# A change to a kernel

A Trainium2 kernel in raw Bass. Each change is traced through the code before it is run; then its result is given, and at the end why.

## The inputs

From the reference program:

~~~python
D_MODEL = 1024
BATCH = 1
SEQ = 512
DEPTH = 2
N_MIXERS = 2
PLE_DIM = 256
D_FF = 4 * D_MODEL
EPS = 1e-6
HG_KDIM = 128
HG_HEADS = D_MODEL // HG_KDIM
HG_VDIM = D_MODEL // HG_HEADS
HG_QK = HG_HEADS * HG_KDIM
HG_V = HG_HEADS * HG_VDIM
HG_CHUNK = 64
N_HGRN = (DEPTH + 1) // 2
MLA_HEADS = 16
MLA_Q_RANK = 384
MLA_KV_RANK = 256
MLA_NOPE = 128
MLA_ROPE = 64
MLA_V = 128
ROPE_BASE = 10000.0
Q_BLOCK = 128
N_MLA = DEPTH // 2
DEPTH_2 = 1
N_MEM = 256
MIX_WIDTH = D_MODEL
DA_WIDTH = MIX_WIDTH // 2
CV_WIDTH = MIX_WIDTH - DA_WIDTH
DA_HEADS = 4
DA_VDIM = DA_WIDTH // DA_HEADS
DA_QKDIM = DA_VDIM // 2
ROT_DIM = DA_QKDIM // 4
ROPE_THETA = 500000.0
CV_KERNEL = 31
X_HEADS = 4
X_HEAD_DIM = D_MODEL // X_HEADS
D_FF_2 = 2816
FFN_KERNEL = 3
Q_COLS = DA_HEADS * 2 * DA_QKDIM
K_COLS = DA_HEADS * 2 * DA_QKDIM
V_COLS = DA_HEADS * DA_VDIM
CV_COLS = 2 * CV_WIDTH
IN_COLS = Q_COLS + K_COLS + V_COLS + CV_COLS
_drawn_inputs = setup_inputs
def setup_inputs(seed=0):
    out = dict(first_inputs(seed))
    for name, value in second_inputs(seed + 1).items():
        if name != "x":
            out[name + "_2"] = value
    return out
def setup_inputs(seed=0):
    import zlib
    import numpy as np
    out = dict(_drawn_inputs(seed))
    spreads = {}
    factors = {'mla_q_norm': 7.23,
     'norm_mix_g_2': 8.0,
     'lam_q1_2': 8.0,
     'lam_k1_2': 8.0,
     'lam_q2_2': 8.0,
     'lam_k2_2': 8.0,
     'subln_g_2': 8.0,
     'cv_dw_b_2': 8.0,
     'cv_ln_g_2': 8.0,
     'cv_ln_b_2': 8.0,
     'norm_cross_g_2': 8.0,
     'norm_mem_g_2': 8.0,
     'norm_ffn_g_2': 8.0,
     'norm_final_g_2': 2.857}
    for name, (base, spread) in spreads.items():
        noise = np.random.default_rng([zlib.crc32(name.encode()), seed]).standard_normal(out[name].shape)
        drawn = base * np.exp(spread * noise) if base else spread * noise
        out[name] = __import__('jax').numpy.asarray(drawn.astype(out[name].dtype))
    for name, factor in factors.items():
        out[name] = (out[name] * factor).astype(out[name].dtype)
    return out
~~~

## The kernel

This version passes the check below. Parts that the changes do not touch are left out, as marked.

~~~python
from contextlib import ExitStack
import numpy as np
import concourse.bass as bass
from concourse import mybir
F32 = mybir.dt.float32
FR = mybir.dt.float32r
I32 = mybir.dt.int32
ALU = mybir.AluOpType
ACT = mybir.ActivationFunctionType
AX = mybir.AxisListType.X
MUL, ADD, SUB = ALU.mult, ALU.add, ALU.subtract
T = 512
TWO_PI = 6.283185307179586
# ... lines 14 to 17 left out
PI_LO = 3.1415925
LAM_INIT = 0.2
def cols(*spans):
    return tuple(spans)
def plan():
    out = []
    k8 = tuple(range(8))
    def tile8(name, layer, c0, ks=k8):
        out.append((name, layer, ks, cols((c0, 128))))
# ... lines 27 to 52 left out
    def values(quad):
        out.append(("mla_w_ukv", 0, (0, 1), tuple((256 * h + 128, 128) for h in range(4 * quad, 4 * quad + 4))))
    values(0)
    rope(0)
    for pair in range(8):
# ... lines 58 to 60 left out
        if pair in (2, 4, 6):
            values(pair // 2)
        if pair < 7:
            rope(pair + 1)
        if pair in (3, 7):
            for o in range(8):
                tile8("mla_w_o", 0, 128 * o, tuple(range(8 * (pair // 4), 8 * (pair // 4) + 8)))
    mlp_ple(1)
    for i in range(4):
        tile8("w_in_2", 0, 1536 + 128 * i)
# ... lines 71 to 83 stand in the diff
    for o in range(8):
        tile8("w_cq_2", 0, 128 * o)
    for o in range(8):
        tile8("w_co_2", 0, 128 * o)
    for g in range(3):
        ks = tuple(range(8 * g, min(8 * g + 8, 22)))
        for i in ks:
            tile8("w_up_2", 0, 128 * i)
            tile8("w_up_2", 0, 2816 + 128 * i)
# ... lines 93 to 95 left out
VECS = [
    ("pre_mix_norm", 16), ("post_mix_norm", 16), ("pre_mlp_norm", 16), ("post_mlp_norm", 16),
    ("ple_norm", 16), ("hg_lb_logits", 24), ("hg_o_norm", 8), ("mla_q_norm", 3), ("mla_kv_norm", 2),
    ("norm_mix_g_2", 8), ("norm_cross_g_2", 8), ("norm_mem_g_2", 8), ("norm_ffn_g_2", 8),
    ("norm_final_g_2", 8), ("subln_g_2", 1), ("cv_dw_b_2", 4), ("cv_ln_g_2", 4), ("cv_ln_b_2", 4),
    ("cv_dw_w_2", 124), ("ffn_dw_w_2", 132), ("lam_q1_2", 64), ("lam_k1_2", 64), ("lam_q2_2", 64),
    ("lam_k2_2", 64),
]
VOFF = {}
_o = 0
for _n, _w in VECS:
# ... lines 107 to 114 stand in the diff
    COFF[_n] = _o
    _o += _w
NCONST = _o
NRES = COFF["scan_f"]
def consts():
    c = np.zeros((128, NCONST), np.float32)
# ... lines 121 to 138 left out
    col = part("col")
# ... lines 140 to 148 left out
class Queue:
    def __init__(self, sem):
        self.sem, self.count, self.ops, self.seen = sem, 0, [], {}
    def wait(self, tokens):
        need = {}
        for t in tokens:
            if t is None:
                continue
            s, v = t
            if self.seen.get(s.name, 0) < v:
                self.seen[s.name] = v
                need[s.name] = (s, v)
        for s, v in need.values():
            self.ops.append((lambda e, s=s, v=v: e.wait_ge(s, v), None))
    def add(self, fn, tokens=(), signal=True):
        self.wait(tokens)
        if signal:
            self.count += 1
        self.ops.append((fn, (self.sem, 1) if signal else None))
        return (self.sem, self.count)
# ... lines 169 to 174 left out
    def last(self):
        return (self.sem, self.count) if self.count else None
# ... lines 177 to 183 left out
        self.ap, self.free = ap, ()
def build(nc, xT, pT, memT, pos, pos2, vec, cst, ws, out):
    PLAN = plan()
    with ExitStack() as ctx:
        def sem(name):
            return ctx.enter_context(nc.semaphore(name))
        def sb(name, shape, dt=F32, st=ctx):
            return st.enter_context(nc.sbuf_tensor(name, shape, dt))
        P, A, V, G, S = (Queue(sem("q_" + n)) for n in ("pe", "act", "dve", "pool", "sp"))
# ... lines 193 to 195 left out
        def release(b, *tokens):
            b.free = tokens
            banks.append(b)
        tables = [None]
        def act(o, i, func, *w, bias=0.0, scale=1.0, accum=None):
            if func in (ACT.Exp, ACT.Ln) and tables[0] != "nle":
                A.add(lambda e: e.preload_act_table_set("natural_log_exp_and_others"), (), signal=False)
                tables[0] = "nle"
            elif func in (ACT.Sigmoid, ACT.Silu, ACT.Sin):
                tables[0] = func
            if accum is None:
                return A.add(lambda e: e.activation(o, i, func, bias=bias, scale=scale), w)
            return A.add(lambda e: e.activation(o, i, func, bias=bias, scale=scale, accum_out=accum), w)
        def tt(o, a, b, op, *w):
            return V.add(lambda e: e.tensor_tensor(o, a, b, op), w)
        def ts(o, a, s1, s2, op0, op1, *w):
            if op1 is None:
                return V.add(lambda e: e.tensor_scalar(o, a, s1, None, op0), w)
            return V.add(lambda e: e.tensor_scalar(o, a, s1, s2, op0, op1), w)
        def stt(o, a, s, b, op0, op1, *w):
            return V.add(lambda e: e.scalar_tensor_tensor(o, a, s, b, op0, op1), w)
        def vcopy(o, a, *w):
            return V.add(lambda e: e.tensor_copy(o, a), w)
        def mm(o, l, r, start, stop, *w, skip=False):
            return P.add(lambda e: e.matmul(o, l, r, start=start, stop=stop, skip_group_check=skip), w, signal=False)
        def transpose(o, i, *w):
            return P.add(lambda e: e.transpose(o, i, ident), w, signal=False)
        def split(src, H, L, *w):
# ... lines 224 to 234 stand in the diff
        rs = [sb(f"rs{i}", [128, T]) for i in range(2)]
        lam = sb("lam", [128, 8])
        def cc(n, a=0, b=None):
            return cs[:, COFF[n] + a:COFF[n] + (dict(CONSTS)[n] if b is None else b)]
        def vv(n, a, b=None):
            return vs[:, VOFF[n] + a:VOFF[n] + (a + 1 if b is None else b)]
        ident, ones, eps = cc("ident"), cc("ones"), cc("col", 4, 5)
        def load(dst, src, name):
# ... lines 243 to 249 stand in the diff
            def __init__(self):
                self.n = 0
                self.raw_free = [None] * NR
                self.used = [None] * NW
                self.held = [False] * NW
            def get(self, name, layer, ks, spans):
                n = self.n
                assert PLAN[n] == (name, layer, ks, spans), (n, PLAN[n], name, layer, ks, spans)
                self.n += 1
                w = len(ks) * sum(c for _, c in spans)
# ... lines 260 to 262 left out
                S.wait([self.raw_free[r]])
                S.add(lambda e: e.dma_start(raw[r][:, 0:w], ws[n, :, 0:w]).then_inc(s_raw[r], 16), signal=False)
# ... lines 265 to 273 left out
            def done(self, s, token):
# ... lines 275 to 280 left out
        K8 = tuple(range(8))
        def fm(o, w, c0, m, src, first=True, last=True, wait=()):
            H, L, ready, _ = w
            n = len(src)
            for k, (sH, sL, tk) in enumerate(src):
                lh, ll = H[:, k, c0:c0 + m], L[:, k, c0:c0 + m]
                mm(o, lh, sH, first and k == 0, False, ready, *tk, *(wait if k == 0 else ()))
                mm(o, lh, sL, False, False)
                mm(o, ll, sH, False, last and k == n - 1)
        def linear(name, layer, c0, src, ks=K8, m=128, w=None):
            w = w or W.get(name, layer, ks, ((c0, m),))
            b = bank()
            fm(b.ap[0:m, 0:src[0][0].shape[-1]], w, 0, m, src, wait=b.free)
            t = P.mark()
            W.done(w[3], t)
            return b, t
        class Linears:
# ... lines 298 to 309 stand in the diff
                    W.done(w[3], t)
                return [(b, t) for b in self.bs]
            def run(self, src):
                for k in range(8):
                    self.step(k, *src[k])
                return self.end()
        def tokens_major(chunks, src, ntok):
            bs = [bank() for _ in range(ntok)]
            nk = 0
            for c, key in enumerate(chunks):
                w = W.get(*key)
                H, L, ready, slot = w
                for tile in range(ntok):
                    tk = slice(128 * tile, 128 * tile + 128)
                    for k in range(len(key[2])):
                        sH, sL, t = src[nk + k]
# ... lines 326 to 329 left out
                last = P.mark()
                W.done(slot, last)
            return bs, last
        rs_n = [0]
        rs_free = [(), ()]
        def rstd(b, t, dim, n=T):
            i = rs_n[0] % 2
            rs_n[0] += 1
            a = act(rs[i][:, 0:n], b.ap[:, 0:n], ACT.Ln, t, t_cs, *rs_free[i], bias=eps, scale=1.0 / dim)
            release(b, a)
            a = act(rs[i][:, 0:n], rs[i][:, 0:n], ACT.Exp, a, scale=-0.5)
            return rs[i][:, 0:n], a, i
        sq, sums = sb("sq", [128, T]), sb("sums", [128, T])
        sq_free, sums_free = [None], [None]
        class Stat:
            def __init__(self, n=T):
                self.n, self.k, self.t = n, 0, None
            def square(self, x, *tk):
                s, q = sums[:, 0:self.n], sq[:, 0:self.n]
                if self.k == 0:
                    a = self.t = act(s, x, ACT.Square, *tk, sums_free[0])
                else:
                    a = act(q, x, ACT.Square, *tk, sq_free[0])
                    self.t = sq_free[0] = tt(s, s, q, ADD, a, self.t)
                self.k += 1
                return a
            def end(self):
                b = bank()
                mm(b.ap[:, 0:self.n], ones, sums[:, 0:self.n], True, True, self.t, t_cs, *b.free)
                t = sums_free[0] = P.mark()
                return b, t
        def sum_squares(tiles, n=T):
            return squares(tiles, n).end()
        def squares(tiles, n=T):
            st_ = Stat(n)
# ... lines 365 to 367 left out
        tmp = [sb(f"tmp{i}", [128, T]) for i in range(2)]
        tmp_free = [(), ()]
# ... lines 370 to 374 left out
        def normed(tiles, gain, dim, dH, dL, free, n=T, stat=None):
            b, t = stat.end() if stat else sum_squares(tiles, n)
            r, tr, ri = rstd(b, t, dim, n)
            res = []
            for k, (x, tk) in enumerate(tiles):
                tm, i = temp()
                v = stt(tm[:, 0:n], x, gain(k), r, MUL, MUL, tr, t_vs, *tk, *tmp_free[i])
                a, l = split(tm[:, 0:n], dH[:, k, :], dL[:, k, :], v, *free)
                tmp_free[i] = (a, l)
                res.append((dH[:, k, :], dL[:, k, :], (a, l)))
            rs_free[ri] = (v,)
            return res
# ... lines 387 to 389 left out
        def add_normed(F, F_t, stat, gain, pre, sums, free=()):
            r, tr, ri = rstd(*stat, 1024)
            src, sums_t = [], []
            for k in range(9):
# ... lines 394 to 401 left out
                if k > 0:
                    j, v2, a = old
# ... lines 404 to 413 left out
        def sum_tiles(F, F_t, toks):
            v = tt(F[:, 0:4, :], F[:, 0:4, :], F[:, 4:8, :], ADD, *toks)
            v = tt(F[:, 0:2, :], F[:, 0:2, :], F[:, 2:4, :], ADD, v)
            v = tt(F[:, 0, :], F[:, 0, :], F[:, 1, :], ADD, v)
            b = bank()
            mm(b.ap[:, :], ones, F[:, 0, :], True, True, v, t_cs, *b.free)
            t = P.mark()
            for k in range(8):
                F_t[k] = (t,)
            return b, t
# ... lines 424 to 437 left out
        def fence():
            ts_ = [q.last() for q in (P, A, V)]
            for q in (P, A, V):
                q.wait(ts_)
        F_new = [()] * 8
        a_t = []
        stat = Stat()
# ... lines 445 to 449 left out
        with ExitStack() as st:
            def s(name, shape, dt=F32):
                return sb("g_" + name, shape, dt, st)
            lb, olb, lt = s("lb", [128, 8]), s("olb", [128, 8]), s("lt", [128, 4, 8])
            lg = [vv("hg_lb_logits", 8 * i, 8 * i + 8) for i in range(3)]
            v = tt(lt[:, 3, :], lg[0], lg[1], ALU.max, t_vs)
            v = tt(lt[:, 3, :], lt[:, 3, :], lg[2], ALU.max, v)
            for i in range(3):
                v1 = tt(lt[:, i, :], lg[i], lt[:, 3, :], SUB, v)
            a = act(lt[:, 0:3, :], lt[:, 0:3, :], ACT.Exp, v1)
            v = tt(lt[:, 3, :], lt[:, 0, :], lt[:, 1, :], ADD, a)
            v = tt(lt[:, 3, :], lt[:, 3, :], lt[:, 2, :], ADD, v)
# ... lines 462 to 473 stand in the diff
                                              for n in ("f", "k", "G", "qd", "ki", "ke", "kT", "Ab"))
            dec = [s(f"dec{d}", [128, 8]) for d in range(2)]
            St = [s(f"St{d}", [128, 7, 128]) for d in range(2)]
            for d in range(2):
                t_zero = V.add(lambda e, x=Ab[d]: e.memset(x[:, :], 0.0))
            vt_free = ()
            qs_free, sg_free = [(), ()], [(), ()]
            f_free, gate_free, ab_free, kt_free, st_free = ([()] * 2 for _ in range(5))
            y_t = [None] * 8
# ... lines 483 to 486 left out
            def project(head, part):
# ... lines 488 to 502 left out
                else:
# ... lines 504 to 506 left out
                    tm, ti = temp()
# ... lines 508 to 511 left out
            def project_v(head):
                nonlocal vt_t, vt_free
                if head % 4 == 0:
# ... lines 515 to 520 left out
                    for i, b in enumerate(bs):
                        d = act(Vt[:, i, :], b.ap[:, :], ACT.Copy, t, *vt_free, *([t_rc0] if head == 0 else []),
                                scale=rc0[:, i:i + 1])
                        vt_t.append(d)
                        release(b, d)
            def gates(head):
# ... lines 527 to 529 left out
                for d in range(2):
# ... lines 531 to 534 left out
                    if d == 0:
                        t_G = V.add(lambda e: e.tensor_tensor_scan(G_[0][:, :], scan[:, 0, :], f_[0][:, :], 0.0, MUL, ADD),
                                    [a, t_sc, *fr])
                        last = slice(63, 512, 64)
                    else:
                        t_G = V.add(lambda e: e.tensor_tensor_scan(G_[1][:, ::-1], scan[:, 1, ::-1], f_[1][:, ::-1],
                                                                   0.0, MUL, ADD), [a, t_sc, *fr])
                        last = slice(0, 512, 64)
# ... lines 543 to 558 left out
            def recur(head, res):
# ... lines 560 to 562 left out
                for d in range(2):
                    t_qd, t_ki, t_ke, t_dec = res[d]
                    b = bank()
                    for n in range(4):
                        transpose(b.ap[:, 128 * n:128 * n + 128], ke[d][:, 128 * n:128 * n + 128], t_ke, t_cs, *b.free)
                    t_kT = act(kT[d][:, :], b.ap[:, :], ACT.Copy, P.mark(), *kt_free[d])
                    release(b, t_kT)
                    b = bank()
# ... lines 571 to 577 stand in the diff
                    release(b, t_A)
                    order = list(range(8)) if d == 0 else list(range(7, -1, -1))
                    ub = [bank(), bank()]
                    t_u = [None, None]
                    for half in range(2):
                        js = [j for j in range(7) if order[j] % 2 == half]
# ... lines 584 to 603 left out
            def outputs(head, tok_):
# ... lines 605 to 626 left out
                tm, ti = temp()
                a = act(tm[:, :], ob.ap[:, :], ACT.Copy, t_o, *tmp_free[ti])
                release(ob, a)
                st_ = Stat()
                st_.square(tm[:, :], a)
                return tm, ti, st_
            def out_normed(head, tok_):
                tm, ti, st_ = tok_
# ... lines 635 to 638 left out
                r, tr, ri = rstd(b, t, 128)
# ... lines 640 to 650 left out
            lin = None
            for head in range(8):
# ... lines 653 to 655 left out
                else:
                    lin = Linears([("hg_w_out", 0, 128 * o) for o in range(3)])
# ... lines 658 to 673 left out
            pend = lin.end()
            rs_free[ri0] = (V.last(),)
            fence()
        def out_group(F, F_t, name, layer, src, ks, first, last, pend=None, mid=None):
            st_ = Stat() if last else None
            for o in range(8):
                b, t = pend.pop(0) if pend else linear(name, layer, 128 * o, src, ks)
                into(F, F_t, o, b, t, first)
                if mid and o == 4:
                    mid()
# ... lines 684 to 694 stand in the diff
                if pre:
                    a = act(aH[:, o, :], h[:, o, :], ACT.Copy, v, *free, scale=pre(o))
                    l = stt(aL[:, o, :], h[:, o, :], pre(o), aH[:, o, :].bitcast(F32), MUL, SUB, a, *free)
                    res.append((aH[:, o, :], aL[:, o, :], (a, l)))
                    a = st_.square(h[:, o, :], v)
                    h_t[o] = (v, a)
            return res, st_
        def p_load(layer):
            S.wait([*tmp_free[0], *tmp_free[1]])
            return [load(tmp[k][:, :], pT[layer, :, k, :], f"d_p{layer}{k}") for k in range(2)]
# ... lines 705 to 710 left out
        def mlp_ple(layer, F, F_t, stat, tables, pre_next, keys_next):
            with ExitStack() as st:
# ... lines 713 to 716 left out
                def embed(j, half):
# ... lines 718 to 720 left out
                    for i in (2 * half, 2 * half + 1):
                        b = bank()
                        fm(b.ap[:, :], w, 128 * i, 128, p_in, wait=b.free)
# ... lines 724 to 734 left out
                stat = stat.end()
                embed(0, 1)
                p_done = P.last()
                lin = Linears([("w_mlp_in", layer, 128 * i) for i in range(3)])
                x_t, sums_t = add_normed(F, F_t, stat, lambda k: vv("post_mix_norm", 8 * layer + k),
# ... lines 740 to 744 left out
                pend = lin.run(x_t)
                r, tr, ri = rstd(*sum_tiles(F, F_t, sums_t), 1024)
                for g in range(4):
                    u_t = []
                    for i in range(8):
# ... lines 750 to 754 left out
                        v2 = tt(q_[j][:, :], r_[j][:, :], r_[j][:, :], MUL, v, *q_free[j])
# ... lines 756 to 787 left out
        def rope_tables(C, Sn, posb, posf, wk, inv, sign, pos_dram, name, toks):
            S.wait([V.last(), A.last()])
# ... lines 790 to 811 left out
        def softmax(b, n, t, Pd, stat, scale, *free, neg=None):
            v = V.add(lambda e: e.tensor_reduce(stat[:, 0:1], b.ap[:, 0:n], AX, ALU.max), [t, *free])
            v = ts(stat[:, 0:1], stat[:, 0:1], -scale if neg is None else neg, None, MUL, None, v)
            a = act(Pd, b.ap[:, 0:n], ACT.Exp, v, *free, bias=stat[:, 0:1], scale=scale, accum=stat[:, 1:2])
            release(b, a)
            return V.add(lambda e: e.reciprocal(stat[:, 2:3], stat[:, 1:2]), [a])
        C, Sn = sb("C", [128, T]), sb("Sn", [128, T])
        f_mem = ExitStack()
        F = sb("F", [128, 8, T], F32, f_mem)
        F_t = list(F_new)
# ... lines 822 to 828 left out
        stat = out_group(F, F_t, "hg_w_out", 0, y_t, K8, True, True, pend, lambda: p_split(p_t))
        a_t, pend, sums_t = mlp_ple(0, F, F_t, stat, make_tables(0, pos, "d_pos"), lambda k: vv("pre_mix_norm", 8 + k),
                                    [("mla_w_in", 0, 128 * i) for i in (3, 4, 0)])
        with ExitStack() as st:
            def s(name, shape, dt=F32):
                return sb("m_" + name, shape, dt, st)
# ... lines 835 to 890 left out
            def rope_in(hd):
                w = W.get("mla_w_uq", 0, (0, 1, 2), ((192 * hd + 128, 64), (192 * hd + 320, 64)))
                b = bank()
                fm(b.ap[:, :], w, 0, 128, cq_t, wait=b.free)
# ... lines 895 to 913 left out
            def heads_in(hd):
# ... lines 915 to 919 left out
                for n, dH, dL, src in (("q", qnH, qnL, cq_t), ("k", knH, knL, kv_t)):
                    b = bank()
                    fm(b.ap[:, :], ws_[n], 128 * i, 128, src, wait=b.free)
# ... lines 923 to 952 left out
            def turned(hd, ready):
                i = hd % 2
                tk = []
                for kt in range(4):
                    b = bank()
                    for n in range(4):
                        transpose(b.ap[:, 128 * n:128 * n + 128], Pb[i][:, n, 128 * kt:128 * kt + 128], ready[n], *b.free)
                    x = split(b.ap[:, :], PH[:, kt, :], PL[:, kt, :], P.mark(), *p_free)
                    release(b, *x)
                    tk.append(x)
                Pb_free[i] = (P.mark(),)
                return tk
            def values(hd, tk):
                nonlocal v_free, p_free
                b = bank()
                vc = slice(128 * (hd % 4), 128 * (hd % 4) + 128)
                for kt in range(4):
                    mm(b.ap[:, :], VH[:, kt, vc], PH[:, kt, :], kt == 0, False, *tk[kt], *ws_["v"], *b.free)
                    mm(b.ap[:, :], VH[:, kt, vc], PL[:, kt, :], False, False)
                    mm(b.ap[:, :], VL[:, kt, vc], PH[:, kt, :], False, kt == 3)
                t = P.mark()
                p_free = (t,)
                if hd % 4 == 3:
                    v_free = (t,)
                x = split(b.ap[:, :], uH[:, hd % 8, :], uL[:, hd % 8, :], t, *o_free)
                release(b, *x)
                o_t[hd % 8] = (uH[:, hd % 8, :], uL[:, hd % 8, :], x)
# ... lines 980 to 982 left out
            F_t = [tuple(mem_t)] * 8
            rotate(rope_in(0))
            sc = scores(0, heads_in(0))
            for hd in range(16):
                ahead = hd % 8 != 7
                turn = hd % 2 == 0 and hd < 14
                nxt = heads_in(hd + 1) if ahead else None
                rope = rope_in(hd + 2) if turn else None
                tk = turned(hd, sc)
                if ahead:
                    sc = scores(hd + 1, nxt)
# ... lines 994 to 996 left out
                if hd == 7:
                    out_group(F, F_t, "mla_w_o", 0, o_t, K8, True, False)
                    o_free = (P.mark(),)
                    sc = scores(8, heads_in(8))
                if hd % 4 == 3 and hd < 15:
                    values_in(hd // 4 + 1)
            p_t = p_load(1)
            mix_stat = out_group(F, F_t, "mla_w_o", 0, o_t, tuple(range(8, 16)), False, True, mid=lambda: p_split(p_t, P.last()))
# ... lines 1005 to 1030 stand in the diff
                b1, t1 = pend.pop(0) if pend else linear("w_in_2", 0, 1536 + 128 * i, a_t)
                b2, t2 = pend.pop(0) if pend else linear("w_in_2", 0, 2048 + 128 * i, a_t)
                tm, ti = temp()
                v = tt(tm[:, :], b2.ap[:, :], r, MUL, t2, tr, *tmp_free[ti])
                release(b2, v)
                a = act(tm[:, :], tm[:, :], ACT.Sigmoid, v)
                v = tt(cp[:, i, 32:544], b1.ap[:, :], r, MUL, t1)
                release(b1, v)
                v = tt(cp[:, i, 32:544], cp[:, i, 32:544], tm[:, :], MUL, v, a)
# ... lines 1040 to 1060 stand in the diff
            for n, b in enumerate(bs):
                a = act(VH[:, n, :], b.ap[:, :], ACT.Copy, t, t_rc, scale=rc[:, n:n + 1])
# ... lines 1063 to 1073 stand in the diff
                b, t = linear("w_in_2", 0, c0, a_t)
                tm, ti = temp()
                v = tt(tm[:, :], b.ap[:, :], r, MUL, t, *tmp_free[ti])
                release(b, v)
                b = bank()
                mm(b.ap[:, :], cc("perm_d"), tm[:, :], True, True, v, *b.free)
                t = P.mark()
                tm2, ti2 = temp()
                v2 = tt(tm2[:, :], b.ap[:, :], Sn[:, :], MUL, t, t_S, *tmp_free[ti2])
                release(b, v2)
                v = tt(tm[:, :], tm[:, :], C[:, :], MUL, t, t_C)
                v = tt(tm[:, :], tm[:, :], tm2[:, :], ADD, v, v2)
                tmp_free[ti2] = (v,)
                x = split(tm[:, :], dH, dL, v, *free)
                tmp_free[ti] = x
# ... lines 1089 to 1097 stand in the diff
                done = []
# ... lines 1099 to 1118 stand in the diff
                qk_free = (t,)
                return done
            def turned(done):
                nonlocal Pb_free
                tk = []
                for kt in range(4):
                    b = bank()
                    for n in range(kt, 4):
                        transpose(b.ap[:, 128 * n:128 * n + 128],
                                  Pc[0][:, P_at[n] + 128 * kt:P_at[n] + 128 * kt + 128], done[n], *b.free)
                    x = split(b.ap[:, 128 * kt:512], PH[:, kt, 128 * kt:512], PL[:, kt, 128 * kt:512], P.mark(), *p_free)
                    release(b, *x)
                    tk.append(x)
                Pb_free = (P.mark(), done[-1])
                return tk
            def values(hd, tk):
# ... lines 1135 to 1137 left out
                for kt in range(4):
                    c = slice(128 * kt, 512)
                    mm(b.ap[:, c], VH[:, kt, vc], PH[:, kt, c], kt == 0, False, *tk[kt], *V_t, *b.free, skip=True)
                    mm(b.ap[:, c], VH[:, kt, vc], PL[:, kt, c], False, False, skip=True)
                    mm(b.ap[:, c], VL[:, kt, vc], PH[:, kt, c], False, kt == 3, skip=True)
                t = P.mark()
                p_free = (t,)
# ... lines 1145 to 1151 stand in the diff
                v = stt(tm[:, :], tm[:, :], lam[:, 5:6], r2, MUL, MUL, tr2, t, t_sub)
                rs_free[ri2] = (v,)
                x = split(tm[:, :], uH[:, hd, :], uL[:, hd, :], v)
# ... lines 1155 to 1168 stand in the diff
            t = P.mark()
# ... lines 1170 to 1206 stand in the diff
            rc = s("rc", [128, 3, 4])
            v = columns(r, tr, rc[:, 0, :])
            rs_free[ri] = (P.last(),)
            t_rc = ts(rc[:, 1, :], rc[:, 0, :], 1.0 / 16, None, MUL, None, v)
            t_rc = ts(rc[:, 2, :], rc[:, 0, :], -1.0 / 16, None, MUL, None, v)
            y_done = P.last()
            V_t = []
            for half in range(2):
                bs, t = tokens_major([("w_ckv_2", 0, (2 * kk, 2 * kk + 1), ((1024 + 512 * half, 512),))
# ... lines 1216 to 1221 left out
            qH, qL = ([s(f"{n}{i}", [128, 2, T], FR) for i in range(2)] for n in ("qH", "qL"))
# ... lines 1223 to 1229 left out
            q_free, Pb_free = [(), ()], [m_t[7][2], m_t[7][2]]
# ... lines 1231 to 1270 left out
            def head_values(hd, tk):
                nonlocal p_free
                for d in range(2):
# ... lines 1274 to 1284 left out
                    o_t.append((oh, ol, x))
                p_free = (t,)
            sc = head_scores(0, head_in(0))
            for hd in range(4):
                nxt = head_in(hd + 1) if hd < 3 else None
                tk = head_turned(hd, sc)
                if hd < 3:
                    sc = head_scores(hd + 1, nxt)
                head_values(hd, tk)
# ... lines 1294 to 1299 stand in the diff
            F = s("F", [128, 8, T])
            rf, trf, rif = rstd(*stat_h, 1024)
            xb = [s(f"xb{i}", [128, T]) for i in range(2)]
            xb_free = [(), ()]
            cb = [[s(f"cb{i}{j}", [128, T]) for j in range(2)] for i in range(2)]
            cb_free = [[(), ()], [(), ()]]
            u_free = ()
            for g in range(3):
                ks = tuple(range(8 * g, min(8 * g + 8, 22)))
# ... lines 1309 to 1332 left out
            st_ = Stat()
# ... lines 1334 to 1339 left out
            r, tr, ri = rstd(*st_.end(), 1024)
            s_out = sem("d_out")
            for k in range(8):
                v = stt(F[:, k, :], h[:, k, :], vv("norm_final_g_2", k), r, MUL, MUL, tr, t_vs, *h_t[k])
                S.wait([v])
                S.add(lambda e, k=k: e.dma_start(out[:, k, :], F[:, k, :]).then_inc(s_out, 16), signal=False)
            S.wait([(s_out, 128)])
# ... lines 1347 to 1349 left out
        def _(e):
            S.emit(e)
        @block.gpsimd
        def _(e):
            G.emit(e)
        @block.scalar
        def _(e):
            A.emit(e)
        @block.vector
        def _(e):
            V.emit(e)
        @block.tensor
        def _(e):
# ... lines 1363 to 1370 left out
    vec = np.zeros((128, NVEC), np.float32)
# ... lines 1372 to 1383 left out
    for i, (name, layer, ks, spans) in enumerate(pl):
# ... lines 1385 to 1398 left out
def kernel(**inputs):
# ... lines 1400 to 1403 left out
    for name, a in _pack(inputs).items():
        arrays[f"in_{name}"] = a
        args.append(nc.dram_tensor(f"in_{name}", a.shape, mybir.dt.from_np(a.dtype), kind="ExternalInput").ap())
    args.append(nc.dram_tensor("out_0", (128, 8, T), F32, kind="ExternalOutput").ap())
# ... lines 1408 to 1411 left out
~~~

## The check

Each version is built for the chip and then run in the instruction-level simulator with its race detector on. The run must end, and the outputs must be finite and agree with the reference within bounds. A version can fail by a data race, a semaphore race, a deadlock, NaN or inf, wrong values, a read of memory that it has not written, or a refusal by the build. The simulator fills memory that was never written with NaN and refuses most reads of bytes that still belong to an earlier tile. The race detector takes semaphore waits and drains, with what follows from them, as order. Queue order serves between TensorE's matmuls and transposes, except in the row-tile case below; on another engine it does not order a compute instruction's write after an earlier compute instruction's read, whatever the distance. It also counts as data races, when nothing orders them, two engines on one PSUM bank and 32-partition quadrant, reads included; two matmuls from different row tiles of one tiling mode into one bank and quadrant; and two Pool instructions in which different Q7 cores both read or both write the same 16 partitions, the cores being counted from each operand's start partition. A wait on an engine's compute instruction covers its earlier compute instructions. Most reads of SBUF or PSUM bytes last written under another tensor's name are refused, padding included.

## Change 1, to the kernel above

~~~diff
--- before.py
+++ after.py
@@ -71,13 +71,16 @@
         tile8("w_in_2", 0, 2048 + 128 * i)
     for kk in range(4):
         out.append(("w_in_2", 0, (2 * kk, 2 * kk + 1), cols((1024, 512))))
+    tile8("w_in_2", 0, 0)
+    tile8("w_in_2", 0, 512)
     for h in range(4):
-        tile8("w_in_2", 0, 128 * h)
-        tile8("w_in_2", 0, 512 + 128 * h)
+        if h < 3:
+            tile8("w_in_2", 0, 128 * h + 128)
+            tile8("w_in_2", 0, 512 + 128 * h + 128)
+        tile8("w_ckv_2", 0, 256 * h)
+        tile8("w_ckv_2", 0, 256 * h + 128)
     for o in range(8):
         tile8("w_out_2", 0, 128 * o)
-    for o in range(8):
-        tile8("w_ckv_2", 0, 128 * o)
     for half in range(2):
         for kk in range(4):
             out.append(("w_ckv_2", 0, (2 * kk, 2 * kk + 1), cols((1024 + 512 * half, 512))))
@@ -107,8 +110,10 @@
     VOFF[_n] = _o
     _o += _w
 NVEC = _o
+VRES = VOFF["lam_q1_2"]
 CONSTS = [("ident", 128), ("ones", 128), ("perm_m", 128), ("perm_d", 128), ("dup", 128), ("dup_sw", 128),
-          ("neg", 128), ("mask_f", 128), ("mask_b", 128), ("col", 8), ("scan_f", 512), ("scan_b", 512)]
+          ("neg", 128), ("col", 8), ("scan_f", 512), ("scan_b", 512), ("mask_f", 128),
+          ("mask_b", 128)]
 COFF = {}
 _o = 0
 for _n, _w in CONSTS:
@@ -224,11 +229,11 @@
             a = act(H, src, ACT.Copy, *w)
             return a, tt(L, src, H.bitcast(F32), SUB, a, *w)
         cs = sb("cs", [128, NRES])
-        vs = sb("vs", [128, NVEC])
+        vs = sb("vs", [128, VRES])
         h = sb("h", [128, 8, T])
         aH, aL = sb("aH", [128, 8, T], FR), sb("aL", [128, 8, T], FR)
         uH, uL = sb("uH", [128, 8, T], FR), sb("uL", [128, 8, T], FR)
-        NR, NW = 3, 3
+        NR, NW = 2, 3
         raw = [sb(f"raw{i}", [128, 1024]) for i in range(NR)]
         wH = [sb(f"wH{i}", [128, 1024], FR) for i in range(NW)]
         wL = [sb(f"wL{i}", [128, 1024], FR) for i in range(NW)]
@@ -243,7 +248,7 @@
             s = sem(name)
             S.add(lambda e: e.dma_start(dst, src).then_inc(s, 16), signal=False)
             return (s, 16)
-        t_vs = load(vs[:, :], vec, "d_vs")
+        t_vs = load(vs[:, :], vec[:, 0:VRES], "d_vs")
         t_x = [load(h[:, 0:2, :], xT[:, 0:2, :], "d_x0")]
         s_raw = [sem(f"d_raw{i}") for i in range(NR)]
         class Weights:
@@ -298,12 +303,13 @@
             def __init__(self, keys):
                 self.ws = [W.get(name, layer, K8, ((c0, 128),)) for name, layer, c0 in keys]
                 self.bs = [bank() for _ in keys]
-            def step(self, k, sH, sL, tk):
+            def step(self, k, sH, sL, tk, last=None):
+                last = k == 7 if last is None else last
                 for w, b in zip(self.ws, self.bs):
                     H, L, ready, _ = w
                     mm(b.ap[:, :], H[:, k, :], sH, k == 0, False, ready, *tk, *(b.free if k == 0 else ()))
                     mm(b.ap[:, :], H[:, k, :], sL, False, False)
-                    mm(b.ap[:, :], L[:, k, :], sH, False, k == 7)
+                    mm(b.ap[:, :], L[:, k, :], sH, False, last)
             def end(self):
                 t = P.mark()
                 for w in self.ws:
@@ -462,12 +468,22 @@
             v = V.add(lambda e: e.reciprocal(lt[:, 1, :], lt[:, 3, :]), [v])
             v = tt(lb[:, :], lt[:, 0, :], lt[:, 1, :], MUL, v)
             t_lb = ts(olb[:, :], lb[:, :], -1.0, 1.0, MUL, ADD, v)
+            lv, lp = s("lv", [128, 4, 64]), s("lp", [128, 2, 64])
+            t_lv = load(lv[:, :, :], vec[:, VRES:NVEC].rearrange("p (a b) -> p a b", a=4), "d_lam")
+            v = tt(lp[:, :, :], lv[:, 0:4:2, :], lv[:, 1:4:2, :], MUL, t_lv)
+            v = V.add(lambda e: e.tensor_reduce(lam[:, 0:2], lp[:, :, :], AX, ADD), [v])
+            a = act(lam[:, 2:4], lam[:, 0:2], ACT.Exp, v)
+            v = tt(lam[:, 4:5], lam[:, 3:4], lam[:, 2:3], SUB, a)
+            t_lam = ts(lam[:, 4:5], lam[:, 4:5], -LAM_INIT, None, ADD, None, v)
+            t_sub = ts(lam[:, 5:6], vv("subln_g_2", 0), 1.0 - LAM_INIT, None, MUL, None, t_vs)
             Vt = s("Vt", [128, 4, 512])
             rc0 = s("rc0", [128, 4])
             As = s("As", [128, T])
             as_free = ()
-            scan = s("scan", [128, 2, T])
-            t_sc = load(scan[:, :, :], cst[:, NRES:NCONST].rearrange("p (d t) -> p d t", d=2), "d_scan")
+            hc = s("hc", [128, NCONST - NRES])
+            t_sc = load(hc[:, :], cst[:, NRES:NCONST], "d_scan")
+            scan = hc[:, 0:2 * T].rearrange("p (d t) -> p d t", d=2)
+            mask = hc[:, 2 * T:].rearrange("p (d j) -> p d j", d=2)
             qs = [s(f"qs{i}", [128, T]) for i in range(2)]
             sg = [s(f"sg{i}", [128, T]) for i in range(2)]
             f_, k_, G_, qd, ki, ke, kT, Ab = ([s(f"{n}{d}", [128, T]) for d in range(2)]
@@ -571,7 +587,7 @@
                     for n in range(4):
                         c = slice(128 * n, 128 * n + 128)
                         mm(b.ap[:, c], ki[d][:, c], qd[d][:, c], True, True, t_ki, t_qd, *b.free)
-                    m3 = cc("mask_f" if d == 0 else "mask_b").bitcast(I32).unsqueeze(1).to_broadcast([128, 4, 128])
+                    m3 = mask[:, d, :].bitcast(I32).unsqueeze(1).to_broadcast([128, 4, 128])
                     t_A = V.add(lambda e, o=Ab[d][:, :].rearrange("p (n j) -> p n j", j=128), m=m3,
                                 x=b.ap[:, :].rearrange("p (n j) -> p n j", j=128):
                                 e.copy_predicated(o, m, x), [P.mark(), t_zero, *ab_free[d]])
@@ -684,11 +700,11 @@
                 if last:
                     st_.square(F[:, o, :], *F_t[o])
             return st_
-        def residual(name, layer, src, ks, pre, free):
+        def residual(name, layer, src, ks, pre, free, pend=None):
             st_ = Stat() if pre else None
             res = []
             for o in range(8):
-                b, t = linear(name, layer, 128 * o, src, ks)
+                b, t = pend.pop(0) if pend else linear(name, layer, 128 * o, src, ks)
                 v = tt(h[:, o, :], h[:, o, :], b.ap[:, :], ADD, t, *h_t[o])
                 release(b, v)
                 h_t[o] = (v,)
@@ -1005,26 +1021,26 @@
             fence()
         a_t, pend, sums_t = mlp_ple(1, F, F_t, mix_stat, make_tables(2, pos2, "d_pos2"), lambda k: vv("norm_mix_g_2", k),
                                     [("w_in_2", 0, c) for c in (1536, 2048, 1664)])
+        M = 256
+        b_sums = sum_tiles(F, F_t, sums_t)
+        f_mem.close()
+        x_mem = ExitStack()
+        kF = sb("x_kF", [128, 8, M], F32, x_mem)
+        mH, mL = sb("x_mH", [128, 8, M], FR, x_mem), sb("x_mL", [128, 8, M], FR, x_mem)
+        xk_t = []
         with ExitStack() as st:
             def s(name, shape, dt=F32):
                 return sb("d_" + name, shape, dt, st)
-            v = tt(tmp[0][:, 0:64], vv("lam_q1_2", 0, 64), vv("lam_k1_2", 0, 64), MUL, t_vs, *tmp_free[0])
-            v2 = tt(tmp[0][:, 64:128], vv("lam_q2_2", 0, 64), vv("lam_k2_2", 0, 64), MUL, t_vs)
-            v = V.add(lambda e: e.tensor_reduce(lam[:, 0:2], tmp[0][:, 0:128].rearrange("p (a b) -> p a b", a=2),
-                                                AX, ADD), [v, v2])
-            tmp_free[0] = (v,)
-            a = act(lam[:, 2:4], lam[:, 0:2], ACT.Exp, v)
-            v = tt(lam[:, 4:5], lam[:, 3:4], lam[:, 2:3], SUB, a)
-            t_lam = ts(lam[:, 4:5], lam[:, 4:5], -LAM_INIT, None, ADD, None, v)
-            t_sub = ts(lam[:, 5:6], vv("subln_g_2", 0), 1.0 - LAM_INIT, None, MUL, None, t_vs)
+            fence()
+            before = [q.last() for q in (P, A, V)]
             t_C, t_S = rope_t
-            Pc = [s(f"P{i}", [128, 1280]) for i in range(2)]
+            Pc = [s("P0", [128, 1280]), s("P1", [128, 1024])]
             P_at = [0, 128, 384, 768]
             cp = s("cp", [128, 4, 544])
             acc = s("acc", [128, 4, T])
             rc = s("rc", [128, 4])
             v0 = V.add(lambda e: e.memset(cp[:, :, 0:32], 0.0))
-            r, tr, ri = rstd(*sum_tiles(F, F_t, sums_t), 1024)
+            r, tr, ri = rstd(*b_sums, 1024)
             t_rc = columns(r, tr, rc[:, :])
             c_t = []
             for i in range(4):
@@ -1040,21 +1056,36 @@
                 tmp_free[ti] = (v,)
                 c_t.append(v)
             conv_t = list(c_t)
+            def operands(i, k):
+                return acc[:, i, :], cp[:, i, 2 + k:2 + k + 512], vv("cv_dw_w_2", 31 * i + k)
             def taps():
-                for i in range(4):
-                    for k in range(31):
-                        wk = vv("cv_dw_w_2", 31 * i + k)
-                        x = cp[:, i, 2 + k:2 + k + 512]
-                        if k == 0:
-                            conv_t[i] = ts(acc[:, i, :], x, wk, vv("cv_dw_b_2", i), MUL, ADD, c_t[i], v0, t_vs)
-                        else:
-                            conv_t[i] = stt(acc[:, i, :], x, wk, acc[:, i, :], MUL, ADD, conv_t[i])
+                for i in (1, 2, 3):
+                    y, x, wk = operands(i, 0)
+                    conv_t[i] = ts(y, x, wk, vv("cv_dw_b_2", i), MUL, ADD, c_t[i], v0, t_vs)
+                    yield
+                    for k in range(1, 31):
+                        y, x, wk = operands(i, k)
+                        conv_t[i] = stt(y, x, wk, y, MUL, ADD, conv_t[i])
                         yield
-            tap = taps()
+            def taps_pool():
+                y, x, wk = operands(0, 0)
+                v = G.add(lambda e, y=y, x=x, wk=wk: e.tensor_scalar(y, x, wk, vv("cv_dw_b_2", 0), MUL, ADD), [c_t[0], v0, t_vs])
+                for k in range(1, 31):
+                    y, x, wk = operands(0, k)
+                    v1 = G.add(lambda e, x=x, wk=wk: e.tensor_scalar(sq[:, :], x, wk, 0.0, MUL, ADD), [v, sq_free[0]])
+                    v = conv_t[0] = G.add(lambda e, y=y: e.tensor_tensor(y, y, sq[:, :], ADD), [v1])
+                    yield
+            tap, tap_pool = taps(), taps_pool()
             def some_taps(n):
                 for _ in range(n):
                     next(tap, None)
-            some_taps(24)
+            def pool_taps(n):
+                for _ in range(n):
+                    next(tap_pool, None)
+            me = [Pc[k // 4][:, M * (k % 4):M * (k % 4) + M] for k in range(8)]
+            S.wait(before)
+            t_m = [load(Pc[j][:, 0:4 * M], memT[:, 4 * j:4 * j + 4, :].rearrange("p a m -> p (a m)"), f"d_mem{j}")
+                   for j in range(2)]
             VH, VL = s("VH", [128, 4, T], FR), s("VL", [128, 4, T], FR)
             bs, t = tokens_major([("w_in_2", 0, (2 * kk, 2 * kk + 1), ((1024, 512),)) for kk in range(4)], a_t, 4)
             V_t = []
@@ -1063,11 +1094,22 @@
                 v = stt(VL[:, n, :], b.ap[:, :], rc[:, n:n + 1], VH[:, n, :].bitcast(F32), MUL, SUB, a)
                 release(b, v)
                 V_t += [a, v]
-            qH, qL, kH, kL = (s(n, [128, T], FR) for n in ("qH", "qL", "kH", "kL"))
+                some_taps(8)
+            if rs_n[0] % 2 == ri:
+                rs_n[0] += 1
+            m_t = normed([(me[k], (t_m[k // 4],)) for k in range(8)], lambda k: vv("norm_mem_g_2", k), 1024, mH, mL, (), M)
+            def memory_keys(o):
+                b, t = linear("w_ckv_2", 0, 128 * o, m_t)
+                a = act(kF[:, o, :], b.ap[:, 0:M], ACT.Copy, t)
+                release(b, a)
+                xk_t.append(a)
+                pool_taps(2)
+                some_taps(4)
+            qH, qL, dkH, dkL = (s(n, [128, T], FR) for n in ("qH", "qL", "kH", "kL"))
             PH, PL = uH[:, 4:8, :], uL[:, 4:8, :]
             stat = s("stat", [128, 8, 4])
             qk_free = ()
-            Pb_free = ()
+            Pb_free = m_t[7][2]
             p_free = ()
             y_t = [None] * 8
             def rotated(c0, dH, dL, free):
@@ -1089,9 +1131,11 @@
                 return x
             def qk(hd):
                 tq = rotated(128 * hd, qH[:, :], qL[:, :], qk_free)
-                some_taps(3)
-                tk = rotated(512 + 128 * hd, kH[:, :], kL[:, :], qk_free)
-                some_taps(3)
+                some_taps(2)
+                pool_taps(2)
+                tk = rotated(512 + 128 * hd, dkH[:, :], dkL[:, :], qk_free)
+                some_taps(2)
+                pool_taps(2)
                 return (*tq, *tk)
             def scores(hd, ready):
                 nonlocal qk_free
@@ -1099,20 +1143,21 @@
                 for n in range(4):
                     w = 128 * (n + 1)
                     c = slice(128 * n, w)
-                    P0, P1 = (x[:, P_at[n]:P_at[n] + w] for x in Pc)
+                    P0, P1 = Pc[0][:, P_at[n]:P_at[n] + w], Pc[1][:, 512 * (n % 2):512 * (n % 2) + w]
                     vs_ = []
                     for cmp, Pd in ((0, P0), (1, P1)):
                         rr = slice(64 * cmp, 64 * cmp + 64)
                         b = bank()
-                        mm(b.ap[:, 0:w], qH[rr, c], kH[rr, 0:w], True, False, *ready, *b.free, skip=True)
-                        mm(b.ap[:, 0:w], qH[rr, c], kL[rr, 0:w], False, False, skip=True)
-                        mm(b.ap[:, 0:w], qL[rr, c], kH[rr, 0:w], False, False, skip=True)
+                        mm(b.ap[:, 0:w], qH[rr, c], dkH[rr, 0:w], True, False, *ready, *b.free, skip=True)
+                        mm(b.ap[:, 0:w], qH[rr, c], dkL[rr, 0:w], False, False, skip=True)
+                        mm(b.ap[:, 0:w], qL[rr, c], dkH[rr, 0:w], False, False, skip=True)
                         mm(b.ap[:, c], ident, cc("neg"), False, True, skip=True)
                         t = P.mark()
-                        vs_.append(softmax(b, w, t, Pd, stat[:, 4 * cmp + n, :], 0.125, *Pb_free))
+                        vs_.append(softmax(b, w, t, Pd, stat[:, 4 * cmp + n, :], 0.125, *Pb_free,
+                                           *done[n - 2:n - 1]))
                     s0, s1 = stat[:, n, :], stat[:, 4 + n, :]
                     v = tt(s1[:, 3:4], s1[:, 2:3], lam[:, 4:5], MUL, vs_[1], t_lam)
-                    v1 = ts(P0, P0, s0[:, 2:3], None, MUL, None, vs_[0])
+                    v1 = act(P0, P0, ACT.Copy, vs_[0], scale=s0[:, 2:3])
                     v = stt(P0, P1, s1[:, 3:4], P0, MUL, ADD, v, v1)
                     some_taps(3)
                     done.append(v)
@@ -1145,7 +1190,12 @@
                 tm, ti = temp()
                 a = act(tm[:, :], b.ap[:, :], ACT.Copy, t, *tmp_free[ti])
                 release(b, a)
-                b, t = sum_squares([(tm[:, :], (a,))])
+                st_ = Stat()
+                st_.square(tm[:, :], a)
+                return tm, ti, st_
+            def values_normed(hd, tok_):
+                tm, ti, st_ = tok_
+                b, t = st_.end()
                 if rs_n[0] % 2 == ri:
                     rs_n[0] += 1
                 r2, tr2, ri2 = rstd(b, t, 128)
@@ -1155,14 +1205,22 @@
                 tmp_free[ti] = x
                 y_t[hd] = (uH[:, hd, :], uL[:, hd, :], x)
             sc = scores(0, qk(0))
-            for hd in range(4):
-                nxt = qk(hd + 1) if hd < 3 else None
+            nxt = qk(1)
+            memory_keys(0)
+            memory_keys(1)
+            for hd in range(3):
                 tk = turned(sc)
-                if hd < 3:
-                    sc = scores(hd + 1, nxt)
-                values(hd, tk)
-            rs_free[ri] = (V.last(),)
+                sc = scores(hd + 1, nxt)
+                if hd < 2:
+                    nxt = qk(hd + 2)
+                vt = values(hd, tk)
+                memory_keys(2 * hd + 2)
+                memory_keys(2 * hd + 3)
+                values_normed(hd, vt)
             some_taps(200)
+            pool_taps(200)
+            sq_free[0] = conv_t[0]
+            tk = turned(sc)
             b = bank()
             for i in range(4):
                 mm(b.ap[:, :], ones, acc[:, i, :], i == 0, i == 3, conv_t[i], *b.free)
@@ -1170,37 +1228,39 @@
             mu = Pc[1][:, 0:512]
             a = act(mu, b.ap[:, :], ACT.Copy, t, *Pb_free, scale=1.0 / 512)
             release(b, a)
-            d_t = [(tt(acc[:, i, :], acc[:, i, :], mu, SUB, a, t),) for i in range(4)]
-            b, t = sum_squares([(acc[:, i, :], d_t[i]) for i in range(4)])
-            r, tr, ri = rstd(b, t, 512)
+            stat = Stat()
+            d_t = []
+            for i in range(4):
+                v = tt(acc[:, i, :], acc[:, i, :], mu, SUB, a, t)
+                d_t.append((v, stat.square(acc[:, i, :], v)))
+            lin = Linears([("w_out_2", 0, 128 * o) for o in range(3)])
+            for k in range(3):
+                lin.step(k, *y_t[k])
+            b, t = stat.end()
+            rs_free[ri] = (V.last(),)
+            r, tr, rj = rstd(b, t, 512)
+            vt = values(3, tk)
             for i in range(4):
                 v = stt(acc[:, i, :], acc[:, i, :], vv("cv_ln_g_2", i), r, MUL, MUL, tr, t, *d_t[i])
                 a = act(acc[:, i, :], acc[:, i, :], ACT.Silu, v, bias=vv("cv_ln_b_2", i))
                 x = split(acc[:, i, :], uH[:, 4 + i, :], uL[:, 4 + i, :], a, *p_free)
                 y_t[4 + i] = (uH[:, 4 + i, :], uL[:, 4 + i, :], x)
-            rs_free[ri] = (v,)
+            rs_free[rj] = (v,)
+            ri = -1
+            values_normed(3, vt)
+            for k in (4, 5, 6, 7, 3):
+                lin.step(k, *y_t[k], last=k == 3)
+            pend = lin.end()
             fence()
-        f_mem.close()
         with ExitStack() as st:
             def s(name, shape, dt=F32):
                 return sb("x_" + name, shape, dt, st)
-            M = 256
             Pm = s("P", [128, 2, 4, M])
-            me = Pm[:, :, :, :].rearrange("p a b m -> p (a b) m")
+            kH, kL = s("kH", [128, 8, M], FR), s("kL", [128, 8, M], FR)
             Pb = [Pm[:, i, :, :] for i in range(2)]
-            mH, mL = s("mH", [128, 8, M], FR), s("mL", [128, 8, M], FR)
-            kH, kL = s("kH", [128, 8, M], FR), s("kL", [128, 8, M], FR)
-            S.wait([V.last(), A.last(), P.last()])
-            t_m = load(me, memT, "d_mem")
-            m_t = normed([(me[:, k, :], (t_m,)) for k in range(8)], lambda k: vv("norm_mem_g_2", k), 1024, mH, mL, (), M)
             a_done = P.last()
-            a_t, stat_h = residual("w_out_2", 0, y_t, K8, lambda k: vv("norm_cross_g_2", k), (a_done,))
-            k_t = []
-            for o in range(8):
-                b, t = linear("w_ckv_2", 0, 128 * o, m_t)
-                x = split(b.ap[:, 0:M], kH[:, o, :], kL[:, o, :], t)
-                release(b, *x)
-                k_t.append(x)
+            a_t, stat_h = residual("w_out_2", 0, y_t, K8, lambda k: vv("norm_cross_g_2", k), (a_done,), pend)
+            k_t = [split(kF[:, o, :], kH[:, o, :], kL[:, o, :], xk_t[o]) for o in range(8)]
             VH, VL = uH[:, 0:4, :], uL[:, 0:4, :]
             stat_h = stat_h.end()
             r, tr, ri = rstd(*stat_h, 1024)
@@ -1294,6 +1354,7 @@
             a_t, stat_h = residual("w_co_2", 0, o_t, K8, lambda k: vv("norm_ffn_g_2", k), (P.last(),))
             stat_h = stat_h.end()
             fence()
+        x_mem.close()
         with ExitStack() as st:
             def s(name, shape, dt=F32):
                 return sb("c_" + name, shape, dt, st)
~~~

### Trace

1. Hunks in order.
- plan: q/k tiles of head h+1 interleave with two w_ckv_2 tiles; w_ckv_2 after w_out_2 goes.
- CONSTS: masks move behind scan_b; cs loses 256 columns. vs is cut to VRES; raw goes from 3 to 2 buffers.
- Linears.step takes `last`.
- g_ scope: lam from lv/lp; hc holds scan and masks; copy_predicated reads mask.
- residual takes pend.
- f_mem closes early; x_mem holds kF, mH, mL; d_ scope adds a fence; P1 shrinks to 1024.
- Conv row 0 goes to Pool with sq as scratch; memory is loaded into Pc; memory_keys fills kF.
- scores: P1 halves, v1 on ScalarE. values is split in two; loop reordered; w_out_2 started early.
- x_ scope: kH/kL from kF; x_mem closed later.

2. Plan order. Plan: 0, 512; then (128, 640, ckv 0, 128), (256, 768, ckv 256, 384), (384, 896, ckv 512, 640), (ckv 768, 896), then w_out_2. Code: `qk(0)`, `qk(1)`, memory_keys 0 and 1; hd=0: qk(2), keys 2, 3; hd=1: qk(3), keys 4, 5; hd=2: keys 6, 7; Linears takes w_out_2 0..2 and residual pops three before asking for o=3. The assert in get holds.

3. Lambda. Layout is q1, k1, q2, k2 of 64 each, so lv[:, 0:4:2] is (q1, q2) and lv[:, 1:4:2] is (k1, k2). VectorE waits t_lv, ScalarE waits v, VectorE waits a. lam itself outlives the g_ scope. Written before read.

4. Masks. NCONST-NRES = 512+512+256 = 1280; mask is hc[:, 1024:1280] as two blocks of 128. Does copy_predicated wait for the load? Its list has no t_sc, but the scans in gates, earlier on VectorE, wait t_sc, and the recurrence needs gates' results. The wait stands on the same queue.

5. Space in the d_ scope, bytes. cs 904*4=3616; vs 426*4=1704; h 16384; aH/aL 32768; uH/uL 32768; raw 8192; wH/wL 24576; rs 4096; lam 32; sq/sums 4096; tmp 4096; C/Sn 4096: 136424. x_mem 24576; P0 5120; P1 4096; cp 8704; acc 8192; rc 16; VH/VL 16384; q/k 8192; stat 128: 75408. Total 211832 against about 212,800, about 1,000 spare. The old sum was 142568+68240 = 210808. Small padding fits; allocations in left-out lines are not visible.
x_ scope, printed parts: 136424+24576+8192+16384+48+16384 = 202008, leaving about 10,800 for left-out tensors. It grows by 2048 over the old version.

6. Early close of F. Last reader is the ones matmul in sum_tiles, followed by P.mark. The fence makes P, A, V wait for each other before anything writes kF, mH or mL. S waits `before`, taken after the fence, before the DMAs into Pc. Those tokens depend only on loads issued earlier on S, so no cycle forms.

7. Memory normalisation. me[k] is Pc[k//4][:, 256*(k%4)...], loaded as 1024 columns per buffer, each tile carrying t_m[k//4]. The rs index skips ri, so r survives. Heads write Pc after `Pb_free = m_t[7][2]`, a ScalarE and a VectorE token behind every Square and stt that read me. Covered.

8. Pool taps. Operands cp, acc, vs, sq are all SBUF; nothing in PSUM. First trip: waits c_t[0], v0, t_vs. Scratch write waits v and sq_free[0] (normed's last add, evaluated after normed); the add waits v1; the next scratch write waits that add. Can a Stat touch sq meanwhile? Each head squares once, at k==0, which uses sums only. The four-tile Stat follows `sq_free[0] = conv_t[0]`. The ones matmul waits conv_t[0], VectorE's subtraction waits that matmul. The final fence omits Pool, yet TensorE has waited for its last instruction. Same start partition throughout, so cores keep to their own partitions.

9. P1 halves. n=0: done[-2:-1] of an empty list is empty. n=1: done[-1:0] is empty. n=2: done[0:1]; n=3: done[1:2]. Thus the half is rewritten only after its stt. Width 512 at offset 512 ends at 1024. ScalarE's v1 waits vs_[0], the reciprocal, which itself waited for Exp; stt waits v and v1, so stat reuse by VectorE in the next head is behind the ScalarE read.

10. q/k reuse. qk(1) is traced after scores(0) and takes its t as qk_free; qk(2) after scores(1); qk(3) after scores(2). The distinct names dkH/dkL stay clear of kH/kL.

11. Split values. Between values and values_normed come memory_keys, which use neither temp nor sums. For head 3, stat.end() sets sums_free before values(3) squares. VectorE overwrites tm after t from the sums matmul, which waited for the Square. PH: turned(3) follows values(2)'s p_free; the conv split into uH[:, 4+i] uses p_free of values(3), issued before it.

12. `stat = Stat()` rebinds the name scores uses, but scores(3) is already traced. mu overwrites Pc[1] after Pb_free, which holds turned(3)'s mark and done[-1].

13. rs. rs_free[ri] gets V.last() before rstd(512). rj may be either index; values_normed(3) with ri=-1 takes the other, whose free token is set. r of rj is freed only after the four stt.

14. Early w_out_2. k order 0,1,2,4,5,6,7,3; start at 0, stop at 3 only. Three slots are held and no get occurs before lin.end(). Banks: 3 held, plus one each for stat, values and the norm, below 8. Accumulating groups sit in separate banks.

15. x_ scope. kH/kL come from kF with xk_t[o]; all eight entries exist. mH/mL stay live through the memory values. The removed S.wait guarded the DMA into Pm, which is gone; the first Pm writes come after the fence. x_mem closes after a fence.

16. Raw ring of 2: S waits raw_free[r] before each load; the index lines are left out, but NR sizes both lists and the semaphores.

17. Weighing. No order gap or wrong operand appears. The riskiest new access is Pool's scratch in sq, closed by `[v, sq_free[0]]` and `sq_free[0] = conv_t[0]`. The remaining doubt is space, about 1,000 bytes spare in d_ and an unseen part of x_. The forecast is that the version passes.

Verdict before the run: it passes the check (chance of passing: 84 in 100).

### Result

The version passed the check.

## Why change 1 passed

A near version was refused by the build:

~~~text
ValueError: I-2118: Engine Pool is invalid for TensorScalarPtr instruction. Must be DVE. A scalar_tensor_tensor runs only on the Vector engine (DVE), and the compiler refuses the program. Use nc.vector.scalar_tensor_tensor
  line 1405, in build: @block.gpsimd
  line 1407, in _: G.emit(e)
  line 184, in emit: ins = fn(e)
  line 1068, in <lambda>: conv_t[i] = queue.add(lambda e, x=x, y=y, wk=wk: e.scalar_tensor_tensor(y, x, wk, y, MUL, ADD),
~~~

From that version to this one (the hunks that bear on the fault; 3 others are left out):

~~~diff
--- before.py
+++ after.py
@@ -1057,17 +1057,24 @@
                 c_t.append(v)
             conv_t = list(c_t)
-            def taps(queue, tiles):
-                for i in tiles:
-                    for k in range(31):
-                        wk = vv("cv_dw_w_2", 31 * i + k)
-                        x, y, c = cp[:, i, 2 + k:2 + k + 512], acc[:, i, :], vv("cv_dw_b_2", i)
-                        if k == 0:
-                            conv_t[i] = queue.add(lambda e, x=x, y=y, wk=wk, c=c: e.tensor_scalar(y, x, wk, c, MUL, ADD),
-                                                  [c_t[i], v0, t_vs])
-                        else:
-                            conv_t[i] = queue.add(lambda e, x=x, y=y, wk=wk: e.scalar_tensor_tensor(y, x, wk, y, MUL, ADD),
-                                                  [conv_t[i]])
+            def operands(i, k):
+                return acc[:, i, :], cp[:, i, 2 + k:2 + k + 512], vv("cv_dw_w_2", 31 * i + k)
+            def taps():
+                for i in (1, 2, 3):
+                    y, x, wk = operands(i, 0)
+                    conv_t[i] = ts(y, x, wk, vv("cv_dw_b_2", i), MUL, ADD, c_t[i], v0, t_vs)
+                    yield
+                    for k in range(1, 31):
+                        y, x, wk = operands(i, k)
+                        conv_t[i] = stt(y, x, wk, y, MUL, ADD, conv_t[i])
                         yield
-            tap, tap_pool = taps(V, (2, 3)), taps(G, (0, 1))
+            def taps_pool():
+                y, x, wk = operands(0, 0)
+                v = G.add(lambda e, y=y, x=x, wk=wk: e.tensor_scalar(y, x, wk, vv("cv_dw_b_2", 0), MUL, ADD), [c_t[0], v0, t_vs])
+                for k in range(1, 31):
+                    y, x, wk = operands(0, k)
+                    v1 = G.add(lambda e, x=x, wk=wk: e.tensor_scalar(sq[:, :], x, wk, 0.0, MUL, ADD), [v, sq_free[0]])
+                    v = conv_t[0] = G.add(lambda e, y=y: e.tensor_tensor(y, y, sq[:, :], ADD), [v1])
+                    yield
+            tap, tap_pool = taps(), taps_pool()
             def some_taps(n):
                 for _ in range(n):
@@ -1213,4 +1220,5 @@
             some_taps(200)
             pool_taps(200)
+            sq_free[0] = conv_t[0]
             tk = turned(sc)
             b = bank()
~~~

The place most easily broken is the convolution moved to Pool. The near version passed `e.scalar_tensor_tensor(y, x, wk, y, MUL, ADD)` to either queue. With `taps(G, (0, 1))`, the build stopped in `G.emit(e)`: "Engine Pool is invalid for TensorScalarPtr instruction. Must be DVE". The rule comes from the message.

Here `taps` uses only the VectorE helpers `ts` and `stt`. Pool gets tile 0 alone, and each later tap is two instructions: `e.tensor_scalar(sq[:, :], x, wk, 0.0, MUL, ADD)`, then `e.tensor_tensor(y, y, sq[:, :], ADD)`. The build accepts both.

The split needs a product buffer, and it borrows `sq`, which `Stat.square` also writes. `[v, sq_free[0]]` holds Pool behind the last add of `normed`, since `pool_taps` first runs in `qk(0)`, which is traced after `normed`. The per-head statistics in between square once each, at `self.k == 0`, and leave `sq` alone. Then `sq_free[0] = conv_t[0]` makes the four-tile statistic's first write of `sq` wait for Pool's last add. Within Pool, each add waits `v1` and each new product waits `v`. A version without these waits was not run.

On a chip. No chip run of this version is shown, and a pass in the simulator leaves that open.

The trace in hindsight. The forecast was right. Step 8 decided it: it walked the waits around `sq`. It checked that the operands are in SBUF, but not that the opcodes are legal on Pool, which is the point the near version failed on.

Step 13 is false in "rj may be either index". `values_normed(2)` skips `ri` and takes the other index, so the next `rstd` takes `ri`, and rj equals ri. `rs_free[ri] = (V.last(),)` covers exactly that reuse.

The byte counts recount correctly: 211832 used, about 1,000 spare. The result settles the space doubt in both scopes. Step 4 rested on left-out parts of `gates` and `recur`, and step 16 on left-out index lines of `get`.

To carry over. When elementwise work moves from VectorE to Pool, check each opcode as well as each operand: `scalar_tensor_tensor` is refused there. If it is split in two, trace the scratch buffer's other users on both sides of the move.
